# Tenth seven-product quad for column pairs 2 to 9, with new product orders, operand slot sizes, restored operands in the last output pair, and rehoused x, square and probability buffers

A Trainium2 kernel in Tile, reviewed for correctness before it was run.

## The reference

~~~python
import math
import jax
import jax.numpy as jnp
from jax import lax
import numpy as np
D_MODEL = 4096
BATCH = 1
SEQ = 256
DEPTH = 1
MIX_W = D_MODEL
HEAD_DIM = 128
ATTN_W = MIX_W // 2
CONV_W = MIX_W - ATTN_W
N_ATTN_HEADS = ATTN_W // HEAD_DIM
N_CONV_GROUPS = CONV_W // HEAD_DIM
BLOCK = 256
TOPK = 3
QCHUNK = 32
CONV_WIDTH = 3
NUM_BUCKETS = 32
MAX_DISTANCE = 128
EPS = 1e-6
PROJ_W = 4 * ATTN_W + 4 * CONV_W
kernel_name = "hymba_moba_shortconv_t5bias"
def rmsnorm(x, g):
    xf = x.astype(jnp.float32)
    y = xf * lax.rsqrt(jnp.mean(xf * xf, axis=-1, keepdims=True) + EPS)
    return (y * g.astype(jnp.float32)).astype(x.dtype)
def rel_bucket(dist):
    n = jnp.maximum(dist, 0)
    max_exact = NUM_BUCKETS // 2
    nf = jnp.maximum(n, 1).astype(jnp.float32)
    large = max_exact + (jnp.log(nf / max_exact) / math.log(MAX_DISTANCE / max_exact)
                         * (NUM_BUCKETS - max_exact)).astype(jnp.int32)
    large = jnp.minimum(large, NUM_BUCKETS - 1)
    return jnp.where(n < max_exact, n, large)
def moba_attention(q, k, v, rel_bias):
    B, S, H, Dh = q.shape
    nb = -(-S // BLOCK)
    s_pad = nb * BLOCK
    pad = ((0, 0), (0, s_pad - S), (0, 0), (0, 0))
    kp = jnp.pad(k, pad)
    vp = jnp.pad(v, pad)
    kb = kp.reshape(B, nb, BLOCK, H, Dh)
    vb = vp.reshape(B, nb, BLOCK, H, Dh)
    kmean = jnp.mean(kb.astype(jnp.float32), axis=2)
    pos = jnp.arange(S)
    qblk = pos // BLOCK
    gate = jnp.einsum('bshd,bnhd->bhsn', q.astype(jnp.float32), kmean)
    past = jnp.arange(nb)[None, :] < qblk[:, None]
    gate = jnp.where(past[None, None], gate, -jnp.inf)
    k_eff = min(TOPK, nb)
    _, sel = lax.top_k(gate, k_eff)
    valid = jnp.arange(k_eff)[None, :] < qblk[:, None]
    kbh = kb.transpose(0, 3, 1, 2, 4)
    vbh = vb.transpose(0, 3, 1, 2, 4)
    bias_tab = rel_bias.T.astype(jnp.float32)
    b_i = jnp.arange(B)[:, None, None, None]
    h_i = jnp.arange(H)[None, :, None, None]
    kin = jnp.arange(BLOCK)
    scale = Dh ** -0.5
    def chunk(c):
        start = c * QCHUNK
        qpos = start + jnp.arange(QCHUNK)
        q_c = lax.dynamic_slice_in_dim(q, start, QCHUNK, 1)
        sel_c = lax.dynamic_slice_in_dim(sel, start, QCHUNK, 2)
        val_c = lax.dynamic_slice_in_dim(valid, start, QCHUNK, 0)
        k_sel = kbh[b_i, h_i, sel_c]
        v_sel = vbh[b_i, h_i, sel_c]
        kpos = sel_c[..., None] * BLOCK + kin
        dist = qpos[None, None, :, None, None] - kpos
        bias_s = bias_tab[h_i[..., None], rel_bucket(dist)]
        l_sel = jnp.einsum('bqhd,bhqnkd->bhqnk', q_c, k_sel).astype(jnp.float32) * scale + bias_s
        l_sel = jnp.where(val_c[None, None, :, :, None], l_sel, -jnp.inf)
        own = start // BLOCK
        k_own = lax.dynamic_slice_in_dim(kp, own * BLOCK, BLOCK, 1)
        v_own = lax.dynamic_slice_in_dim(vp, own * BLOCK, BLOCK, 1)
        dist_o = qpos[:, None] - (own * BLOCK + kin)[None, :]
        bias_o = bias_tab[:, rel_bucket(dist_o)]
        l_own = jnp.einsum('bqhd,bkhd->bhqk', q_c, k_own).astype(jnp.float32) * scale + bias_o[None]
        l_own = jnp.where((dist_o >= 0)[None, None], l_own, -jnp.inf)
        logits = jnp.concatenate([l_sel.reshape(B, H, QCHUNK, k_eff * BLOCK), l_own], axis=-1)
        p = jax.nn.softmax(logits, axis=-1).astype(v.dtype)
        p_sel = p[..., :k_eff * BLOCK].reshape(B, H, QCHUNK, k_eff, BLOCK)
        p_own = p[..., k_eff * BLOCK:]
        return (jnp.einsum('bhqnk,bhqnkd->bqhd', p_sel, v_sel)
                + jnp.einsum('bhqk,bkhd->bqhd', p_own, v_own))
    out = lax.map(chunk, jnp.arange(S // QCHUNK))
    return jnp.moveaxis(out, 0, 1).reshape(B, S, H, Dh)
def short_conv(u, w):
    S = u.shape[1]
    up = jnp.pad(u, ((0, 0), (CONV_WIDTH - 1, 0), (0, 0)))
    y = up[:, 0:S] * w[0]
    for j in range(1, CONV_WIDTH):
        y = y + up[:, j:j + S] * w[j]
    return y
def setup_inputs(seed: int = 0) -> dict:
    key = jax.random.key(seed)
    ks = jax.random.split(key, 8)
    x = jax.random.normal(ks[0], (BATCH, SEQ, D_MODEL), jnp.float32)
    norm_gain = 1.0 + 0.02 * jax.random.normal(ks[1], (DEPTH, D_MODEL), jnp.float32)
    w_in = jax.random.normal(ks[2], (DEPTH, D_MODEL, PROJ_W), jnp.float32) * D_MODEL ** -0.5
    conv_w = jax.random.normal(ks[3], (DEPTH, CONV_WIDTH, CONV_W), jnp.float32) * CONV_WIDTH ** -0.5
    w_out = jax.random.normal(ks[4], (DEPTH, ATTN_W + CONV_W, D_MODEL), jnp.float32) * (ATTN_W + CONV_W) ** -0.5
    rel_bias = 0.5 * jax.random.normal(ks[5], (NUM_BUCKETS, N_ATTN_HEADS), jnp.float32)
    final_gain = 1.0 + 0.02 * jax.random.normal(ks[6], (D_MODEL,), jnp.float32)
    return {"x": x, "norm_gain": norm_gain, "w_in": w_in, "conv_w": conv_w,
            "w_out": w_out, "rel_bias": rel_bias, "final_gain": final_gain}
def reference(x, norm_gain, w_in, conv_w, w_out, rel_bias, final_gain):
    B, S, _ = x.shape
    split_at = [ATTN_W, 2 * ATTN_W, 3 * ATTN_W, 4 * ATTN_W,
                4 * ATTN_W + CONV_W, 4 * ATTN_W + 2 * CONV_W, 4 * ATTN_W + 3 * CONV_W]
    h = x
    for l in range(DEPTH):
        u = rmsnorm(h, norm_gain[l])
        proj = jnp.einsum('bsd,df->bsf', u, w_in[l])
        q, k, v, z_a, hc, b_gate, c_gate, z_c = jnp.split(proj, split_at, axis=-1)
        q = q.reshape(B, S, N_ATTN_HEADS, HEAD_DIM)
        k = k.reshape(B, S, N_ATTN_HEADS, HEAD_DIM)
        v = v.reshape(B, S, N_ATTN_HEADS, HEAD_DIM)
        attn = moba_attention(q, k, v, rel_bias).reshape(B, S, ATTN_W) * jax.nn.silu(z_a)
        conv = b_gate * short_conv(c_gate * hc, conv_w[l]) * jax.nn.silu(z_c)
        mixed = jnp.concatenate([attn, conv], axis=-1)
        h = h + jnp.einsum('bsf,fd->bsd', mixed, w_out[l])
    return rmsnorm(h, final_gain)
_drawn_inputs = setup_inputs
def setup_inputs(seed=0):
    import zlib
    import numpy as np
    out = dict(_drawn_inputs(seed))
    spreads = {}
    factors = {'norm_gain': 3.477, 'final_gain': 7.926, 'rel_bias': 5.913}
    for name, (base, spread) in spreads.items():
        noise = np.random.default_rng([zlib.crc32(name.encode()), seed]).standard_normal(out[name].shape)
        drawn = base * np.exp(spread * noise) if base else spread * noise
        out[name] = jnp.asarray(drawn.astype(out[name].dtype))
    for name, factor in factors.items():
        out[name] = (out[name] * factor).astype(out[name].dtype)
    return out
~~~

## The kernel before

This version passed the check below.

~~~python
from contextlib import ExitStack
import numpy as np
import concourse.bass as bass
import concourse.tile as tile
from concourse import mybir
from concourse._compat import with_exitstack
from concourse.masks import make_identity
F32 = mybir.dt.float32
F32R = mybir.dt.float32r
BF16 = mybir.dt.bfloat16
AF = mybir.ActivationFunctionType
ALU = mybir.AluOpType
AX = mybir.AxisListType
P = 128
S = 256
D = 4096
KT = D // P
NQ = KT // 2
H = 16
HG = 4
NDP = 4
EPS = 1e-6
SCALE = 128 ** -0.5
MASKED = -1e30
B = 512
QUAD = 4 * B
WARM = 10
PRE_FROM = 2
T1S = 8
T1_LEAD = 3
COPY = 32
T1_AT = 26
AHEAD = 2
PATS = {"7": "PSPSPSPSPSPSPSPP", "8": "PSPSSPSPSSPSPSPP", "n": "PSPSPSPSSPSPSPSP",
        "9": "PSPSSPSSPSSPSSPP", "m": "PSPSSPSPSSPSPSSP", "e": "PSPSPSPSPSPSSPPP", "f": "PSPSSPSPSSPSSPPP"}
KIND = "01999999" "99999999" "099e"
RING = 3
SLOT = 4
LO = 4
HI = 2
OUT_AT = (12, 18, 20, 26, 30, 40)
TS = (5, 7, 9, 11)
AHEAD_HI = 8
LEAD = 2
KEPT = 13
BUCKETS = 32
COPIES = 32
EDGES = [16, 19, 21, 24, 27, 31, 35, 40, 46, 52, 59, 67, 77, 87, 99, 113]
SEVEN = (0, 2, 4, 6, 8, 10, 12, 14, 11)
EIGHT = (1, 3, 5, 7, 9, 13, 15)
FIRST0 = (1, 3, 5, 7, 0, 9, 2, 8, 4, 10, 6, 12, 11, 14, 13, 15)
FIRST = (1, 3, 5, 7, 0, 9, 8, 2, 6, 4, 10, 11, 12, 13, 14, 15)
SECOND = (0, 11, 2, 4, 1, 6, 3, 8, 5, 10, 7, 12, 9, 14, 13, 15)
SWAP = {1: 2, 2: 1, 3: 5, 5: 3, 4: 6, 6: 4, 7: 8, 8: 7}
N_PAIRS = 16
PAIRS = [x for g in range(4) for x in (((0, 1), g), ((2, 3), g))]
PAIRS += [x for g in range(4) for x in (((4, 6), g), ((7, 5), g))]
def in_order(pattern, seven, eight):
    a, b = iter(seven), iter(eight)
    return tuple(next(a) if x == "S" else next(b) for x in pattern)
def of(pattern):
    n = pattern.count("S")
    return in_order(pattern, SEVEN[:n], EIGHT + SEVEN[n:]), set(SEVEN[:n])
ORDERS, SEVENS = zip(*([(FIRST0, {8, 10, 12, 14}), (SECOND, {4, 6, 8, 10, 12, 14})]
                       + [of(PATS[k]) for k in KIND[2:N_PAIRS]]
                       + [(FIRST, {8, 6, 10, 12, 14})] + [of(PATS[k]) for k in KIND[N_PAIRS + 1:]]))
BOTH = {q for q in range(NQ) for a, b in ((0, N_PAIRS), (N_PAIRS, N_PAIRS + NDP)) for p in range(a, b)
        if q in SEVENS[p] and any(q not in SEVENS[x] for x in range(p, b))}
SIZES = [8 if q in BOTH else 7 if any(q in x for x in SEVENS) else 4 for q in range(NQ)]
QUADS = [(p, i, q) for p, order in enumerate(ORDERS) for i, q in enumerate(order)]
PRE = [n for n, (p, i, q) in enumerate(QUADS) if q in SEVENS[p] and p >= PRE_FROM]
RAISE = {(1, 1): 4, (1, 3): 6, (1, 6): 0, (1, 8): 2, (1, 10): 11,
         (N_PAIRS, 6): 0, (N_PAIRS, 8): 2, (N_PAIRS, 10): 4, (N_PAIRS, 12): 11}
M_AT = {(15, 3): 1, (15, 5): 3, (15, 7): 5, (15, 8): 7, (15, 9): 0, (15, 10): 8, (15, 11): 9,
        (15, 13): 2, (15, 14): 6, (15, 15): 4, (16, 0): 10, (16, 2): 11, (16, 3): 12, (16, 5): 13,
        (16, 7): 14, (16, 9): 15}
@with_exitstack
def hymba_layer(ctx: ExitStack, tc: tile.TileContext, xT, xres, gain, w, convw, wout,
                relb, onehot, fgain, out):
    nc = tc.nc
    PSUM = bass.MemoryType.PSUM
    ps_ = ctx.enter_context(tc.tile_pool(name="ps", bufs=1, space=PSUM))
    dram = ctx.enter_context(tc.tile_pool(name="dram", bufs=1, space=bass.MemoryType.DRAM))
    const = ctx.enter_context(tc.tile_pool(name="const", bufs=1, side="left"))
    g_sb = const.tile([P, KT], F32, name="g_sb")
    ident = const.tile([P, P], F32, name="ident")
    make_identity(nc, ident)
    rT = const.tile([P, 2], F32, name="rT")
    rQ = const.tile([P, 2], F32, name="rQ")
    cw = const.tile([P, 16, 3], F32, name="cw")
    sx = const.tile([P, 2, NDP], F32, name="sx")
    ss = const.tile([P, 2, NDP + 1], F32, name="ss")
    const.tile([P, 8], F32, name="pad")
    bias_d = dram.tile([H, COPIES, 384], F32, name="bias_d")
    m_d = dram.tile([NQ, P, 4 * P], F32, name="m_d")
    kt = ctx.enter_context(tc.tile_pool(name="kt", bufs=1, side="left"))
    wp = ctx.enter_context(tc.tile_pool(name="wp", bufs=1, side="left"))
    ep = ctx.enter_context(tc.tile_pool(name="ep", bufs=1, side="left"))
    right = ExitStack()
    pool = right.enter_context(tc.tile_pool(name="attn", bufs=1, side="right"))
    cur = {"pool": pool, "p": 0}
    def bank(n):
        return ps_.tile([P, 512], F32, name=f"p{SWAP[n] if cur['p'] % 2 else n}")
    zero = pool.tile([P, 512], BF16, name="zero", tag="qk", bufs=2)
    nc.vector.memset(zero, 0.0)
    warm = bank(1)
    for _ in range(WARM):
        nc.tensor.matmul(warm, zero[:, :P], zero, start=True, stop=True)
    spare = const.tile([P, 2], F32, name="spare")
    nc.scalar.copy(spare, zero[:, :2])
    A = {}
    def g_at(q):
        return 7 if q in BOTH else 0
    def operands(q):
        A[q] = kt.tile([P, SIZES[q], 2, P], F32R, name=f"k{q}")
        return A[q]
    def sums_of(q, c):
        for dst, a, b, op in ((4, 0, 2, ALU.add), (5, 4, 1, ALU.subtract),
                              (6, 3, 5, ALU.subtract), (g_at(q), 0, 1, ALU.subtract)):
            nc.vector.tensor_tensor(c[:, dst], c[:, a], c[:, b], op)
    def parts(dst, c):
        nc.scalar.copy(dst[:, :, 0], c)
        nc.vector.tensor_tensor(dst[:, :, 1], c, dst[:, :, 0].bitcast(F32), ALU.subtract)
    def x_load(q):
        xr = pool.tile([P, 2, S], F32, name="xr", tag="pt", bufs=4)
        nc.sync.dma_start(xr, xT[q].rearrange("p (k t) -> p k t", k=2))
        return xr
    def x_scaled(q, xr):
        c = ep.tile([P, 8, P], F32, name="c", bufs=2)
        for j in range(2):
            nc.scalar.activation(c[:, 2 * j:2 * j + 2], xr[:, j].rearrange("p (a b) -> p a b", a=2),
                                 AF.Copy, scale=g_sb[:, 2 * q + j:2 * q + j + 1])
        return c
    def x_parts(q, xr):
        dst = operands(q)
        if q in SEVENS[0]:
            c = x_scaled(q, xr)
            sums_of(q, c)
            parts(dst, c[:, :SIZES[q]])
            return
        for j in range(2):
            d, xk = dst[:, 2 * j:2 * j + 2], xr[:, j].rearrange("p (a b) -> p a b", a=2)
            g = g_sb[:, 2 * q + j:2 * q + j + 1]
            nc.scalar.activation(d[:, :, 0], xk, AF.Copy, scale=g)
            nc.vector.scalar_tensor_tensor(d[:, :, 1], xk, g, d[:, :, 0].bitcast(F32),
                                           op0=ALU.mult, op1=ALU.subtract)
    def m_load(q):
        c = ep.tile([P, 8, P], F32, name="c", bufs=2)
        nc.sync.dma_start(c[:, :4], m_d[q].rearrange("p (a b) -> p a b", a=4))
        return c
    def m_parts(q, c):
        dst = operands(q)
        if q in SEVENS[N_PAIRS]:
            sums_of(q, c)
            parts(dst, c[:, :SIZES[q]])
        else:
            parts(dst[:, :4], c[:, :4])
    def made_up(q, c):
        sums_of(q, c)
        parts(A[q][:, 4:7], c[:, 4:7])
        parts(A[q][:, g_at(q):g_at(q) + 1], c[:, g_at(q):g_at(q) + 1])
    def squares(n):
        p, t = divmod(n, 2)
        xq = pool.tile([P, 2, B], F32, name="xq", tag="qk"[t]).rearrange("p n c -> p (n c)")
        nc.sync.dma_start(xq, xres[p][:, t * 2 * B:(t + 1) * 2 * B])
        nc.scalar.activation(xq, xq, AF.Square, accum_out=sx[:, t, p:p + 1])
    def rsqrt(dst, v, n):
        s = const.tile([P, n], F32, name="rs_s", tag=f"rs_s{n}")
        nc.scalar.activation(s, v, AF.Sqrt)
        nc.vector.reciprocal(dst, s)
        for i in range(n):
            nc.vector.scalar_tensor_tensor(s[:, i:i + 1], dst[:, i:i + 1], v[:, i:i + 1], s[:, i:i + 1],
                                           op0=ALU.mult, op1=ALU.add)
        nc.vector.reciprocal(dst, s)
    def token_scale():
        s2 = const.tile([P, 2], F32, name="s2x")
        nc.vector.tensor_reduce(s2, sx, axis=AX.X, op=ALU.add)
        nc.vector.tensor_scalar(s2, s2, 0.25 / D, 0.25 * EPS, op0=ALU.mult, op1=ALU.add)
        rsqrt(rT, s2, 2)
        nc.vector.tensor_scalar(rQ, rT, SCALE, None, op0=ALU.mult)
    def r_(t):
        return rT[:, t:t + 1]
    def bias_rows():
        tab = pool.tile([BUCKETS + 1, H], F32, name="tab", tag="lg", bufs=2)
        nc.vector.memset(tab, MASKED)
        nc.sync.dma_start(tab[:BUCKETS], relb)
        oh = pool.tile([BUCKETS + 1, 384], F32, name="oh", tag="bt", bufs=2)
        nc.sync.dma_start(oh, onehot)
        ps = bank(5)
        nc.tensor.matmul(ps[:H, :384], tab, oh, start=True, stop=True)
        row = pool.tile([H, 384], F32, name="row", tag="lg", bufs=2)
        nc.vector.tensor_copy(row, ps[:H, :384])
        return row
    def bias_store(row):
        nc.sync.dma_start(bias_d, row[:, None, :].to_broadcast([H, COPIES, 384]))
    V, Z, Q, K, QK, SM, PT, AM, BT, MT = [{} for _ in range(10)]
    def bias_load(h):
        if h >= H:
            return
        bt = BT[h] = pool.tile([P, 384], F32, name="bt", bufs=2)
        base = bias_d.offset + h * COPIES * 384
        for a in range(0, P, COPIES):
            for c0, c1, at in ((0, S, P - 1), (S, 384, S - 1)):
                nc.sync.dma_start(bt[a:a + COPIES, c0:c1],
                                  bass.AP(tensor=bias_d.tensor, offset=base + at - a,
                                          ap=[[383, COPIES], [1, c1 - c0]]))
    def turn(h, n):
        g, c = h // HG, (h % HG) * P
        ps = bank(n)
        for i, src in enumerate((Q, K)):
            for t in range(2):
                nc.tensor.transpose(ps[:, i * S + t * P:i * S + (t + 1) * P], src[g][:, t, c:c + P], ident)
        QK[h] = pool.tile([P, 512], F32, name="qk", bufs=2)
        nc.scalar.copy(QK[h], ps)
    def scores(h, n):
        qk, bt = QK.pop(h), BT.pop(h)
        ps = bank(n)
        nc.tensor.matmul(ps[:, :S], qk[:, P:S], qk[:, S:], start=True, stop=True)
        nc.tensor.matmul(ps[:, S:384], qk[:, :P], qk[:, S:384], start=True, stop=True)
        lg = pool.tile([P, 384], F32, name="lg", bufs=2)
        nc.vector.tensor_tensor(lg, ps[:, :384], bt, ALU.add)
        bias_load(h + 2)
        st = pool.tile([P, 6], F32, name="st", bufs=5)
        for i, (a, b) in enumerate(((0, S), (S, 384))):
            nc.vector.tensor_reduce(st[:, i:i + 1], lg[:, a:b], axis=AX.X, op=ALU.max, negate=True)
            nc.scalar.activation(lg[:, a:b], lg[:, a:b], AF.Exp, bias=st[:, i:i + 1],
                                 accum_out=st[:, 2 + i:3 + i])
        nc.vector.reciprocal(st[:, 4:6], st[:, 2:4])
        SM[h] = lg, st
    def probs(h, n):
        ps = bank(n)
        lg, st = SM[h]
        for j in range(3):
            nc.tensor.transpose(ps[:, j * P:(j + 1) * P], lg[:, j * P:(j + 1) * P], ident)
        PT[h] = pool.tile([P, 2 * S], F32, name="pt", bufs=4)[:, :384]
        nc.scalar.copy(PT[h], ps[:, :384])
    def values(h, n):
        g, c = h // HG, (h % HG) * P
        v, pt = V[g][:, :, c:c + P], PT.pop(h)
        st = SM.pop(h)[1]
        ps = bank(n)
        nc.tensor.matmul(ps[:, :P], pt[:, S:], v[:, 0], start=True, stop=True)
        nc.tensor.matmul(ps[:, P:S], pt[:, :P], v[:, 0], start=True, stop=False)
        nc.tensor.matmul(ps[:, P:S], pt[:, P:S], v[:, 1], start=False, stop=True)
        AM[h] = pool.tile([P, 2, P], F32, name="am", bufs=2)
        for t in range(2):
            nc.vector.scalar_tensor_tensor(AM[h][:, t], ps[:, t * P:(t + 1) * P], st[:, 5 - t:6 - t],
                                           Z[g][:, t, c:c + P], op0=ALU.mult, op1=ALU.mult)
    def m_tile(k):
        if k % 2 == 0:
            if k < H:
                t = ep.tile([P, 8, P], F32, name="c", bufs=2)[:, :4].rearrange("p (k a) c -> p k (a c)", k=2)
            else:
                t = cur["pool"].tile([P, 2, S], F32, name="mt", bufs=2)
            MT[k // 2] = t
        return MT[k // 2][:, k % 2]
    def m_store(k):
        if k % 2:
            nc.sync.dma_start(m_d[k // 2], MT.pop(k // 2).rearrange("p k t -> p (k t)"))
    def mixed(h, n):
        am = AM.pop(h)
        ps = bank(n)
        for t in range(2):
            nc.tensor.transpose(ps[:, t * P:(t + 1) * P], am[:, t], ident)
        nc.scalar.copy(m_tile(h), ps[:, :S])
        m_store(h)
    cv = {}
    right2 = ExitStack()
    def open_conv():
        right.close()
        cur["pool"] = right2.enter_context(tc.tile_pool(name="conv", bufs=1, side="right"))
        nc.sync.dma_start(cw, convw)
    def conv(k, n):
        j = (k % 4) * P
        s, b = cv["s"][:, :, j:j + P], cv["b"][:, :, j:j + P]
        ps = bank(n)
        for t in range(2):
            nc.tensor.transpose(ps[:, t * P:(t + 1) * P], s[:, t], ident)
        for t in range(2):
            nc.tensor.transpose(ps[:, S + t * P:S + (t + 1) * P], b[:, t], ident)
        y = cur["pool"].tile([P, S], F32, name="y", bufs=4)
        nc.scalar.activation(y, ps[:, :S], AF.Copy, scale=cw[:, k, 2:3])
        for i in (1, 2):
            nc.vector.scalar_tensor_tensor(y[:, i:], ps[:, :S - i], cw[:, k, 2 - i:3 - i], y[:, i:],
                                           op0=ALU.mult, op1=ALU.add)
        nc.vector.tensor_tensor(m_tile(16 + k), ps[:, S:], y, ALU.mult)
        m_store(16 + k)
    ENDS = ((3, 1, 1), (2, 1, 0), (4, 0, 0), (8, 0, 1))
    def early(acc):
        es = cur["es"] = ep.tile([P, 4, B], F32, name="es")
        nc.scalar.copy(es[:, 0], acc[1])
        nc.vector.tensor_tensor(es[:, 1], acc[6], es[:, 0], ALU.add)
        nc.vector.tensor_tensor(es[:, 2], acc[7], es[:, 1], ALU.add)
        nc.vector.tensor_tensor(es[:, 1::2], acc[5][:, None, :].to_broadcast([P, 2, B]), es[:, 1:3], ALU.subtract)
    def part(t, n):
        return cur["es"][:, 2 * (1 - t) + n]
    def scaled(e, r):
        nc.scalar.activation(e, e, AF.Copy, scale=r)
    def two_done(dsts, rows):
        for b_, t, n in ENDS:
            nc.vector.scalar_tensor_tensor(dsts[n][:, t], cur["acc"][b_], rows[n][:, t:t + 1], part(t, n),
                                           op0=ALU.mult, op1=ALU.add)
    def qk_end(g):
        Q[g], K[g] = (pool.tile([P, 2, B], F32, name=x) for x in "qk")
        two_done((Q[g], K[g]), (rQ, rT))
    def vz_end(g):
        V[g], Z[g] = (pool.tile([P, 2, B], F32, name=x, tag=y) for x, y in ("vq", "zk"))
        two_done((V[g], Z[g]), (rT, rT))
        nc.scalar.activation(Z[g], Z[g], AF.Silu)
    def hc_end(g):
        if g == 0:
            open_conv()
        h, s = cur["pool"].tile([P, 2, B], F32, name="ch", tag="hz"), cur["pool"].tile([P, 2, B], F32, name="s")
        cv["s"] = s
        two_done((h, s), (rT, rT))
        nc.vector.tensor_tensor(s, s, h, ALU.mult)
    def zb_end(g):
        z, b = cur["pool"].tile([P, 2, B], F32, name="cz", tag="hz"), cur["pool"].tile([P, 2, B], F32, name="b")
        cv["b"] = b
        two_done((z, b), (rT, rT))
        nc.scalar.activation(z, z, AF.Silu)
        nc.vector.tensor_tensor(b, b, z, ALU.mult)
    fin = {}
    def open_out():
        right2.close()
        fin["pool"] = ctx.enter_context(tc.tile_pool(name="fin", bufs=1, side="right"))
        fin["hg"] = fin["pool"].tile([P, 2, D], F32, name="hg")
        out_load(0)
    def out_load(p):
        nc.sync.dma_start(fin["hg"][:, :, 2 * p * B:2 * (p + 1) * B], xres[p].rearrange("p (t f) -> p t f", t=2))
    def gain_load(p):
        gf = fin["gf"] = ep.tile([P, 8, P], F32, name="c", bufs=2).rearrange("p n c -> p (n c)")
        nc.sync.dma_start(gf, bass.AP(tensor=fgain.tensor, offset=fgain.offset + p * 2 * B,
                                      ap=[[0, P], [1, 2 * B]]))
    def row_of(p, t):
        return fin["hg"][:, t, 2 * p * B:2 * (p + 1) * B]
    def pair_of(t):
        return cur["es"][:, 2 * (1 - t):2 * (2 - t)].rearrange("p n c -> p (n c)")
    def out_early(p, acc):
        early(acc)
        if p == NDP - 1:
            for t in (0, 1):
                added(p, t)
        gain_load(p)
    def out_end(p):
        for b_, t, n in ENDS:
            nc.vector.tensor_tensor(part(t, n), cur["acc"][b_], part(t, n), ALU.add)
    def added(p, t):
        nc.vector.tensor_tensor(row_of(p, t), row_of(p, t), pair_of(t), ALU.add)
    def squared(p, t):
        nc.scalar.activation(pair_of(t), row_of(p, t), AF.Square, accum_out=ss[:, t, p:p + 1])
    def gained(p, t):
        nc.vector.tensor_tensor(row_of(p, t), row_of(p, t), fin["gf"], ALU.mult)
    def last_end(t, acc_):
        n = acc_ in (3, 8)
        row = row_of(NDP - 1, t)[:, n * B:(n + 1) * B]
        nc.vector.tensor_tensor(row, cur["acc"][acc_], row, ALU.add)
        at = NDP - (acc_ in (3, 4))
        nc.scalar.activation(part(t, n), row, AF.Square, accum_out=ss[:, t, at:at + 1])
    def summed(t):
        s2 = fin["s", t] = const.tile([P, 2], F32, name="s2", bufs=2)
        nc.vector.tensor_reduce(s2[:, 1:], ss[:, t, :NDP], axis=AX.X, op=ALU.add)
        nc.vector.tensor_scalar(s2[:, 1:], s2[:, 1:], 0.25 / D, 0.25 * EPS, op0=ALU.mult, op1=ALU.add)
    def finish(t):
        s2, at = fin["s", t], NDP
        nc.vector.tensor_scalar(s2[:, :1], ss[:, t, at:at + 1], 0.25 / D, s2[:, 1:], op0=ALU.mult, op1=ALU.add)
        rf = const.tile([P, 1], F32, name="rf", bufs=2)
        rsqrt(rf, s2[:, :1], 1)
        for n, (a, b) in enumerate(((0, 512), (512, 1024), (1024, 2048), (2048, 3072), (3072, 4096))):
            row = fin["hg"][:, t, a:b]
            if n == 2:
                nc.scalar.activation(row, row, AF.Copy, scale=rf)
            elif n == 4:
                nc.vector.scalar_tensor_tensor(row, row, rf, fin["gf"], op0=ALU.mult, op1=ALU.mult)
            else:
                nc.vector.tensor_scalar(row, row, rf, None, op0=ALU.mult)
            nc.sync.dma_start(out[t * P:(t + 1) * P, a:b], row)
    quads = QUADS
    raws, xrs, halves, sums, kept_at = {}, {}, {}, {}, []
    t1_d = [dram.tile([COPY, P * B // COPY], F32, name=f"t1_{j}") for j in range(T1S)]
    t1s, t1_next = {}, [0]
    def source(n):
        return w[n] if n < w.shape[0] else wout[n - w.shape[0]]
    def parted(n):
        flat = source(n).rearrange("p c -> (p c)")
        return flat[:P * B].rearrange("(a c) -> a c", a=COPY), flat[P * B:].rearrange("(p c) -> p c", p=P)
    def by_rows(t1):
        return t1.rearrange("a (r c) -> (a r) c", c=B)
    def first_sum(n):
        t1 = t1s[n] = t1_d[PRE.index(n) % T1S]
        b12, rest = parted(n)
        nc.sync.dma_start(t1, b12)
        nc.gpsimd.dma_start(by_rows(t1), rest[:, :B], accum_op=ALU.add)
    def load(n):
        if n >= len(quads):
            return
        p, i, q = quads[n]
        raw = raws[n] = wp.tile([P, QUAD], F32, name="raw", bufs=AHEAD + 1)
        src = source(n)
        if p == 0:
            if i == 0:
                nc.scalar.dma_start(g_sb, gain)
                xr = xrs[q] = pool.tile([P, 2, S], F32, name="xr", tag="pt", bufs=4)
                nc.scalar.dma_start(xr[:, 1], xT[q][:, S:])
            else:
                xrs[q] = x_load(q)
        if n < LEAD:
            for j in range(4):
                nc.sync.dma_start(raw[:, j * B:(j + 1) * B], src[:, j * B:(j + 1) * B])
                if n == 0 and j == 0:
                    nc.sync.dma_start(xrs[q][:, 0], xT[q][:, :S])
        elif n in PRE:
            nc.sync.dma_start(raw[:, :B], by_rows(t1s.pop(n)))
            last = nc.sync.dma_start(raw[:, B:], parted(n)[1])
        else:
            last = nc.sync.dma_start(raw, src)
        if n >= T1_AT and len(t1s) < T1_LEAD and t1_next[0] < len(PRE):
            with tc.issue_after(last.ins):
                first_sum(PRE[t1_next[0]])
            t1_next[0] += 1
    def units_of(n):
        p, i, q = quads[n]
        if q in SEVENS[p]:
            return [(n, "raw", 0, (((4, 5),), ((1, 1),), ((6, 3),), ((3, 2),))),
                    (n, "sum", 0, (((5, 6),), ((g_at(q), 7),), ((2, 4),)))]
        a, b = (((1, 3), (0, 8)), ((1, 2), (0, 4))), (((3, 3), (2, 8)), ((3, 2), (2, 4)))
        if n < LEAD or p == N_PAIRS + NDP - 1 and i >= KEPT:
            return [(n, "raw", 0, a), (n, "raw", 2, b)]
        return [(n, "raw", 0, a + b)]
    units = [u for n in range(len(quads)) for u in units_of(n)]
    def split(u):
        n, kind, at, products = units[u]
        first = u == 0 or units[u - 1][0] != n
        p, i, q = quads[n]
        if first:
            load(n + AHEAD)
            if p == 0:
                x_parts(q, xrs.pop(q))
            if q in SEVENS[p]:
                raw = raws[n].rearrange("p (b c) -> p b c", b=4)
                k = sum(x in SEVENS[p] for x in ORDERS[p][:i])
                if k % 2 and N_PAIRS <= p < N_PAIRS + NDP - 1:
                    t = fin["hg"][:, 0, D - 3 * B:].rearrange("p (b c) -> p b c", b=3)
                else:
                    t = (cur["pool"] if k % 2 and p < N_PAIRS else wp).tile([P, 3, B], F32, name="sum")
                sums[n] = t
                if n not in PRE:
                    nc.vector.tensor_tensor(raw[:, 0], raw[:, 0], raw[:, 1], ALU.add)
                nc.vector.tensor_tensor(t[:, 0], raw[:, 0], raw[:, 2], ALU.subtract)
                nc.vector.tensor_tensor(t[:, 1:], raw[:, 1::2], t[:, :1].to_broadcast([P, 2, B]), ALU.subtract)
        src = raws[n] if kind == "raw" else sums[n].rearrange("p b c -> p (b c)")
        m = len(products) * B
        src = src[:, at * B:at * B + m]
        if p == N_PAIRS + NDP - 1 and i >= KEPT:
            spot = ORDERS[p][2 * len(kept_at):]
            kept_at.append(u)
            hi, lo = (kt.tile([P, SIZES[k], 2, P], F32R, name=f"k{k}")
                      .rearrange("p n h c -> p (n h c)") for k in spot[:2])
        else:
            hi = wp.tile([P, SLOT * B], F32R, name="hi", bufs=RING)
            lo = wp.tile([P, SLOT * B], F32R, name="lo", bufs=RING)
        step = B if n < LEAD else m if m < 4 * B else LO * B
        for a in range(0, m, step):
            half = step if step < 2 * HI * B else HI * B
            for b in range(a, a + step, half):
                nc.scalar.copy(hi[:, b:b + half], src[:, b:b + half])
            c = slice(a, a + step)
            nc.vector.tensor_tensor(lo[:, c], src[:, c], hi[:, c].bitcast(F32), ALU.subtract)
        halves[u] = hi, lo
    def tasks_of(p):
        t = {}
        def put(at, f, *a):
            t.setdefault(at, []).append((f, a))
        if p < 8 and p % 2:
            for at, f, j, n in ((4, turn, 0, 1), (5, turn, 1, 6), (7, scores, 0, 7), (8, scores, 1, 5),
                                (9, turn, 2, 1), (11, probs, 0, 6), (12, turn, 3, 7), (13, scores, 2, 5),
                                (14, probs, 1, 1), (15, scores, 3, 6)):
                put(at, f, p // 2 * HG + j, n)
        elif 2 <= p <= 8:
            for j, (at, banks) in enumerate(zip(((4, 8), (6, 10), (8, 12), (11, 14)),
                                                ((1, 7), (6, 1), (5, 5), (7, 6)))):
                for f, a_, n in zip((values, mixed), at, banks):
                    put(a_, f, (p - 2) // 2 * HG + j, n)
        elif p == N_PAIRS + 1:
            put(8, root_table)
        elif p in (10, 12, 14):
            for j in range(4):
                put(4 + 3 * j, conv, (p - 10) // 2 * 4 + j, (7, 5, 1, 6)[j])
        return t
    def heads_of(p):
        if p <= 8 and p % 2 == 0 and p:
            return {6: [(probs, (p // 2 * HG - 2, 1))], 7: [(probs, (p // 2 * HG - 1, 6))]}
        if p == N_PAIRS:
            t = {9 + 4 * j: [(conv, (12 + j, (1, 6, 7, 5)[j]))] for j in range(4)}
            t[23] = [(open_out, ())]
            return t
        if p > N_PAIRS:
            return {OUT_AT[j]: [(f, (p - N_PAIRS - 1, t))] for j, (f, t) in
                    enumerate((f, t) for f in (added, squared, gained) for t in (1, 0))}
        return {}
    def root_table():
        nc.scalar.activation(spare[:, :1], cur["es"][:, 0, :1], AF.Square)
        nc.scalar.activation(spare[:, 1:], spare[:, :1], AF.Sqrt)
    ENDERS = ([x for g in range(4) for x in ((qk_end, g), (vz_end, g))]
              + [x for g in range(4) for x in ((hc_end, g), (zb_end, g))])
    m_order = list(M_AT.values())
    m_raw = {}
    acc = {}
    for n in range(AHEAD):
        load(n)
    split(0)
    split(1)
    last_seven = [max(i for i, q in enumerate(o) if q in SEVENS[p]) for p, o in enumerate(ORDERS)]
    plan = {}
    for u, (n, kind, at, products) in enumerate(units):
        for pr in products:
            for a_, b_ in pr:
                plan.setdefault((quads[n][0], b_), []).append((u, a_))
    first_of = {pb: x[0] for pb, x in plan.items()}
    last_of = {pb: x[-1] for pb, x in plan.items()}
    def block(u, hi, lo, b0, a_, b_, what="hl"):
        p, i, q = quads[units[u][0]]
        h_, l_ = hi[:, b0 * B:(b0 + 1) * B], lo[:, b0 * B:(b0 + 1) * B]
        s0, s1 = first_of[p, b_] == (u, a_), last_of[p, b_] == (u, a_)
        if s0 and "h" in what:
            acc[b_] = bank(b_)
        a, b = A[q][:, a_, 0], A[q][:, a_, 1]
        if "h" in what:
            nc.tensor.matmul(acc[b_], a, h_, start=s0, stop=False)
            nc.tensor.matmul(acc[b_], b, h_, start=False, stop=False)
        if "l" in what:
            nc.tensor.matmul(acc[b_], a, l_, start=False, stop=s1)
    behind, tasks, kept, raised = None, {}, [], {}
    for u, (n, kind, at, products) in enumerate(units):
        p, i, q = quads[n]
        cur["p"] = p
        start_of_quad = u == 0 or units[u - 1][0] != n
        end_of_quad = u + 1 == len(units) or units[u + 1][0] != n
        early_now = end_of_quad and i == last_seven[p]
        if u + 2 < len(units) and not early_now:
            split(u + 2)
        if start_of_quad and i == 0:
            behind, tasks = 0, heads_of(p)
            if p > N_PAIRS and p != N_PAIRS + NDP - 2:
                out_load(p - N_PAIRS)
        hi, lo = halves.pop(u)
        late = u in kept_at
        if late:
            kept.append((u, hi, lo, products))
        todo = [(b0, a_, b_) for b0, pr in enumerate(products) for a_, b_ in pr
                if not (late and b_ in (3, 2))]
        g = AHEAD_HI if len(products) > 2 and not late else 1
        for j0 in range(0, len(todo), g):
            for x in todo[j0:j0 + g] if g > 1 else ():
                block(u, hi, lo, *x, what="h")
            for x in todo[j0:j0 + g]:
                block(u, hi, lo, *x, what="l" if g > 1 else "hl")
                if behind is not None:
                    behind += 1
                    for f, args in tasks.pop(behind, []):
                        f(*args)
        if not end_of_quad:
            continue
        if p == 0:
            if 4 <= i < 4 + 2 * NDP:
                squares(i - 4)
            if i == 0:
                row = bias_rows()
            if i == 12:
                token_scale()
        if p == 1 and i in (0, 4, 5):
            if i:
                bias_load(i - 4)
            else:
                bias_store(row)
        if i == last_seven[p]:
            assert not tasks
            behind, tasks = 0, tasks_of(p)
            if p < N_PAIRS:
                early(acc)
                rows = (rQ if p < 8 and p % 2 == 0 else rT, rT)
                for j, (_, t, c) in enumerate(ENDS):
                    tasks.setdefault(TS[j] if i < NQ - 2 else 4 + j, []).append((scaled, (part(t, c), rows[c][:, t:t + 1])))
            else:
                out_early(p - N_PAIRS, acc)
            split(u + 2)
        if (p, i) == (N_PAIRS + NDP - 2, NQ - 1):
            out_load(NDP - 2)
        if (p, i) in M_AT:
            if not m_raw:
                m_raw[M_AT[p, i]] = m_load(M_AT[p, i])
            at = m_order.pop(0)
            assert at == M_AT[p, i]
            m_parts(at, m_raw.pop(at))
            if m_order:
                m_raw[m_order[0]] = m_load(m_order[0])
        if (p, i + 1) in RAISE:
            q = RAISE[p, i + 1]
            raised[q] = x_load(q) if p < N_PAIRS else m_load(q)
        if (p, i) in RAISE:
            q = RAISE[p, i]
            made_up(q, x_scaled(q, raised.pop(q)) if p < N_PAIRS else raised.pop(q))
        if i == NQ - 1:
            assert not tasks, (p, tasks)
            cur["acc"] = dict(acc)
            if p < N_PAIRS:
                ENDERS[p][0](ENDERS[p][1])
            elif p < N_PAIRS + NDP - 1:
                out_end(p - N_PAIRS)
    last_end(0, 4)
    summed(0)
    last_end(0, 8)
    finish(0)
    for acc_ in (3, 2):
        for u, hi, lo, products in kept:
            for b0, pr in enumerate(products):
                for a_, b_ in pr:
                    if b_ == acc_:
                        block(u, hi, lo, b0, a_, b_)
        last_end(1, acc_)
        if acc_ == 3:
            summed(1)
    finish(1)
_OUTS = [((S, D), "float32")]
def _layout(x, norm_gain, w_in, conv_w, w_out, rel_bias, final_gain):
    def blocks(src, p, c1, c2):
        b1, b2 = src[:, :, c1:c1 + B], src[:, :, c2:c2 + B]
        made = []
        for i, q in enumerate(ORDERS[p]):
            first, rest = b2[2 * q], np.concatenate((b1[2 * q], b2[2 * q + 1], b1[2 * q + 1]), axis=1)
            if NQ * p + i in PRE:
                made.append(np.concatenate((first.reshape(-1), rest.reshape(-1))).reshape(P, QUAD))
            else:
                made.append(np.concatenate((first, rest), axis=1))
        return made
    w = w_in[0].reshape(KT, P, 4 * 4096)
    w_quads = []
    for p, ((c1, c2), g) in enumerate(PAIRS):
        w_quads += blocks(w, p, c1 * 2048 + g * B, c2 * 2048 + g * B)
    w_quads = np.stack(w_quads)
    wo = w_out[0].reshape(KT, P, D)
    wo_quads = []
    for p in range(NDP):
        wo_quads += blocks(wo, N_PAIRS + p, 2 * p * B, (2 * p + 1) * B)
    wo_quads = np.stack(wo_quads)
    dist = 255 - np.arange(384)
    bucket = np.where(dist < 0, BUCKETS,
                      np.where(dist < 16, dist, 15 + np.searchsorted(EDGES, dist, side="right")))
    onehot = (bucket[None, :] == np.arange(BUCKETS + 1)[:, None]).astype(np.float32)
    return {
        "xT": x[0].T.reshape(NQ, 2, P, S).transpose(0, 2, 1, 3).reshape(NQ, P, 2 * S),
        "xres": x[0].reshape(2, P, NDP, 2 * B).transpose(2, 1, 0, 3).reshape(NDP, P, 4 * B),
        "gain": norm_gain[0].reshape(KT, P).T,
        "w": w_quads,
        "convw": conv_w[0].reshape(3, 16, P).transpose(2, 1, 0),
        "wout": wo_quads,
        "relb": rel_bias,
        "onehot": onehot,
        "fgain": final_gain,
    }
def kernel(**inputs):
    import concourse.bacc as _bacc
    from concourse.bass_utils import run_bass_kernel_spmd as _run
    laid = _layout(**{k: np.asarray(v) for k, v in inputs.items()})
    nc = _bacc.Bacc("TRN2", target_bir_lowering=False, num_devices=1,
                    dynamic_dma_scratch_size=1024)
    arrays, args = {}, []
    for name, a in laid.items():
        a = np.ascontiguousarray(a)
        arrays[f"in_{name}_dram"] = a
        args.append(nc.dram_tensor(f"in_{name}_dram", a.shape, mybir.dt.from_np(a.dtype),
                                   kind="ExternalInput").ap())
    for i, (shape, dtype) in enumerate(_OUTS):
        dt = mybir.dt.from_np(np.dtype(dtype))
        args.append(nc.dram_tensor(f"out_{i}_dram", shape, dt, kind="ExternalOutput").ap())
    with tile.TileContext(nc) as tc:
        hymba_layer(tc, *args)
    r = _run(nc, [arrays], core_ids=[0])
    return r.results[0]["out_0_dram"][None]
~~~

## The change

The change lets ten of the sixteen K quads use the seven-product form in pairs 2 to 9, by adding quad 9 and a pattern "t". Quad 9 keeps both its raw block and its difference, while quads 14 and 11 no longer do. Their raw first block is reloaded from `m_d` in the last output pair through `BACK`. The SBUF this costs is recovered by moving the x loads to the q/k slots, the squares to `es`, and shrinking `pt` to 384 columns.

~~~diff
--- before.py
+++ after.py
@@ -31,10 +31,11 @@
 COPY = 32
 T1_AT = 26
 AHEAD = 2
 PATS = {"7": "PSPSPSPSPSPSPSPP", "8": "PSPSSPSPSSPSPSPP", "n": "PSPSPSPSSPSPSPSP",
-        "9": "PSPSSPSSPSSPSSPP", "m": "PSPSSPSPSSPSPSSP", "e": "PSPSPSPSPSPSSPPP", "f": "PSPSSPSPSSPSSPPP"}
-KIND = "01999999" "99999999" "099e"
+        "9": "PSPSSPSSPSSPSSPP", "m": "PSPSSPSPSSPSPSSP", "e": "PSPSPSPSPSPSSPPP", "f": "PSPSSPSPSSPSSPPP",
+        "t": "PSSPSSSPSSPSSSPP"}
+KIND = "01tttttt" "tt999999" "099e"
 RING = 3
 SLOT = 4
 LO = 4
 HI = 2
@@ -45,10 +46,10 @@
 KEPT = 13
 BUCKETS = 32
 COPIES = 32
 EDGES = [16, 19, 21, 24, 27, 31, 35, 40, 46, 52, 59, 67, 77, 87, 99, 113]
-SEVEN = (0, 2, 4, 6, 8, 10, 12, 14, 11)
-EIGHT = (1, 3, 5, 7, 9, 13, 15)
+SEVEN = (0, 2, 4, 6, 8, 10, 12, 14, 11, 9)
+EIGHT = (1, 3, 5, 7, 13, 15)
 FIRST0 = (1, 3, 5, 7, 0, 9, 2, 8, 4, 10, 6, 12, 11, 14, 13, 15)
 FIRST = (1, 3, 5, 7, 0, 9, 8, 2, 6, 4, 10, 11, 12, 13, 14, 15)
 SECOND = (0, 11, 2, 4, 1, 6, 3, 8, 5, 10, 7, 12, 9, 14, 13, 15)
 SWAP = {1: 2, 2: 1, 3: 5, 5: 3, 4: 6, 6: 4, 7: 8, 8: 7}
@@ -63,14 +64,18 @@
     return in_order(pattern, SEVEN[:n], EIGHT + SEVEN[n:]), set(SEVEN[:n])
 ORDERS, SEVENS = zip(*([(FIRST0, {8, 10, 12, 14}), (SECOND, {4, 6, 8, 10, 12, 14})]
                        + [of(PATS[k]) for k in KIND[2:N_PAIRS]]
                        + [(FIRST, {8, 6, 10, 12, 14})] + [of(PATS[k]) for k in KIND[N_PAIRS + 1:]]))
-BOTH = {q for q in range(NQ) for a, b in ((0, N_PAIRS), (N_PAIRS, N_PAIRS + NDP)) for p in range(a, b)
-        if q in SEVENS[p] and any(q not in SEVENS[x] for x in range(p, b))}
+BOTH = {q for q in range(NQ) for p in range(N_PAIRS)
+        if q in SEVENS[p] and any(q not in SEVENS[x] for x in range(p, N_PAIRS))}
+LAST = N_PAIRS + NDP - 1
+BACK = dict(zip(((LAST, 2), (LAST, 6)), (q for q in ORDERS[LAST] if q in SEVENS[LAST - 1] - SEVENS[LAST] - BOTH)))
+assert set(BACK.values()) | BOTH >= {q for p in range(N_PAIRS, LAST) for q in SEVENS[p] - SEVENS[LAST]}
+assert all(q in SEVENS[x] for q in BACK.values() for x in range(N_PAIRS + 1, LAST))
 SIZES = [8 if q in BOTH else 7 if any(q in x for x in SEVENS) else 4 for q in range(NQ)]
 QUADS = [(p, i, q) for p, order in enumerate(ORDERS) for i, q in enumerate(order)]
 PRE = [n for n, (p, i, q) in enumerate(QUADS) if q in SEVENS[p] and p >= PRE_FROM]
-RAISE = {(1, 1): 4, (1, 3): 6, (1, 6): 0, (1, 8): 2, (1, 10): 11,
+RAISE = {(1, 1): 4, (1, 3): 6, (1, 6): 0, (1, 8): 2, (1, 10): 11, (1, 12): 9,
          (N_PAIRS, 6): 0, (N_PAIRS, 8): 2, (N_PAIRS, 10): 4, (N_PAIRS, 12): 11}
 M_AT = {(15, 3): 1, (15, 5): 3, (15, 7): 5, (15, 8): 7, (15, 9): 0, (15, 10): 8, (15, 11): 9,
         (15, 13): 2, (15, 14): 6, (15, 15): 4, (16, 0): 10, (16, 2): 11, (16, 3): 12, (16, 5): 13,
         (16, 7): 14, (16, 9): 15}
@@ -120,12 +125,25 @@
             nc.vector.tensor_tensor(c[:, dst], c[:, a], c[:, b], op)
     def parts(dst, c):
         nc.scalar.copy(dst[:, :, 0], c)
         nc.vector.tensor_tensor(dst[:, :, 1], c, dst[:, :, 0].bitcast(F32), ALU.subtract)
-    def x_load(q):
-        xr = pool.tile([P, 2, S], F32, name="xr", tag="pt", bufs=4)
+    def x_tile(i):
+        if i % 2 == 0:
+            cur["xr"] = pool.tile([P, 2, 2, S], F32, name="xr", tag="qk"[i // 2 % 2])
+        return cur["xr"][:, i % 2]
+    def x_load(i, q):
+        xr = x_tile(i)
         nc.sync.dma_start(xr, xT[q].rearrange("p (k t) -> p k t", k=2))
         return xr
+    def x_again(q):
+        c = ep.tile([P, 8, P], F32, name="c", bufs=2)
+        nc.sync.dma_start(c[:, :4], xT[q].rearrange("p (a b) -> p a b", a=4))
+        return c
+    def scale_again(q, c):
+        for j in range(2):
+            x = c[:, 2 * j:2 * j + 2]
+            nc.scalar.activation(x, x, AF.Copy, scale=g_sb[:, 2 * q + j:2 * q + j + 1])
+        return c
     def x_scaled(q, xr):
         c = ep.tile([P, 8, P], F32, name="c", bufs=2)
         for j in range(2):
             nc.scalar.activation(c[:, 2 * j:2 * j + 2], xr[:, j].rearrange("p (a b) -> p a b", a=2),
@@ -160,9 +178,11 @@
         parts(A[q][:, 4:7], c[:, 4:7])
         parts(A[q][:, g_at(q):g_at(q) + 1], c[:, g_at(q):g_at(q) + 1])
     def squares(n):
         p, t = divmod(n, 2)
-        xq = pool.tile([P, 2, B], F32, name="xq", tag="qk"[t]).rearrange("p n c -> p (n c)")
+        if n == 0:
+            cur["xq"] = ep.tile([P, 4, B], F32, name="es")
+        xq = cur["xq"][:, 2 * t:2 * t + 2].rearrange("p n c -> p (n c)")
         nc.sync.dma_start(xq, xres[p][:, t * 2 * B:(t + 1) * 2 * B])
         nc.scalar.activation(xq, xq, AF.Square, accum_out=sx[:, t, p:p + 1])
     def rsqrt(dst, v, n):
         s = const.tile([P, n], F32, name="rs_s", tag=f"rs_s{n}")
@@ -231,9 +251,9 @@
         ps = bank(n)
         lg, st = SM[h]
         for j in range(3):
             nc.tensor.transpose(ps[:, j * P:(j + 1) * P], lg[:, j * P:(j + 1) * P], ident)
-        PT[h] = pool.tile([P, 2 * S], F32, name="pt", bufs=4)[:, :384]
+        PT[h] = pool.tile([P, 384], F32, name="pt", bufs=4)
         nc.scalar.copy(PT[h], ps[:, :384])
     def values(h, n):
         g, c = h // HG, (h % HG) * P
         v, pt = V[g][:, :, c:c + P], PT.pop(h)
@@ -399,12 +419,12 @@
         src = source(n)
         if p == 0:
             if i == 0:
                 nc.scalar.dma_start(g_sb, gain)
-                xr = xrs[q] = pool.tile([P, 2, S], F32, name="xr", tag="pt", bufs=4)
+                xr = xrs[q] = x_tile(i)
                 nc.scalar.dma_start(xr[:, 1], xT[q][:, S:])
             else:
-                xrs[q] = x_load(q)
+                xrs[q] = x_load(i, q)
         if n < LEAD:
             for j in range(4):
                 nc.sync.dma_start(raw[:, j * B:(j + 1) * B], src[:, j * B:(j + 1) * B])
                 if n == 0 and j == 0:
@@ -595,12 +615,16 @@
             if m_order:
                 m_raw[m_order[0]] = m_load(m_order[0])
         if (p, i + 1) in RAISE:
             q = RAISE[p, i + 1]
-            raised[q] = x_load(q) if p < N_PAIRS else m_load(q)
+            raised[q] = x_again(q) if p < N_PAIRS else m_load(q)
         if (p, i) in RAISE:
             q = RAISE[p, i]
-            made_up(q, x_scaled(q, raised.pop(q)) if p < N_PAIRS else raised.pop(q))
+            made_up(q, scale_again(q, raised.pop(q)) if p < N_PAIRS else raised.pop(q))
+        if (p, i + 1) in BACK:
+            raised[BACK[p, i + 1]] = m_load(BACK[p, i + 1])
+        if (p, i) in BACK:
+            parts(A[BACK[p, i]][:, :1], raised.pop(BACK[p, i])[:, :1])
         if i == NQ - 1:
             assert not tasks, (p, tasks)
             cur["acc"] = dict(acc)
             if p < N_PAIRS:
~~~

## The check

The check is the build for the chip, then a run in the instruction-level simulator with its race detector on. The run must end, and the outputs must be finite and agree with the reference within bounds. The ways it can end:

A. it passes
B. a data race: two accesses to the same memory (SBUF, PSUM or DRAM) that nothing orders, a PSUM bank conflict among them
C. a semaphore race: a wait that different increments can meet, or an increment or clear that is not ordered with a wait and can change what the wait sees
D. deadlock or hang: instructions wait on each other for ever, whether the build finds the cycle, the simulator stops, or the run times out
E. NaN or inf turns up in an output or on the way
F. wrong values: finite, but they differ from the reference by more than the check allows
G. a read of memory that was never written or still holds another tile's data, or an access out of bounds
H. the build refuses the kernel: no space, an operand or instruction that the hardware rules do not allow, or a check of the builder such as low-precision accumulation
I. the chip stops the program with an error

## The review, before the run

**Space.** `BOTH` goes from {14, 11} to {9}. `SIZES` then sums to 8 + 9·7 + 6·4 = 95 instead of 93, so `kt` grows by 2 KiB per partition. `pt` shrinks from 4 × 2 KiB to 4 × 1.5 KiB, which gives exactly 2 KiB back while the attn pool is open. The conv pool (about 26 KiB) and `hg` (32 KiB) stay under the attn pool's roughly 32.1 KiB. It fits wherever the old version did.

**x tiles.** `x_tile` puts two quads in one 4 KiB tile, alternating tags q and k, one slot each. `load(n+2)` for even n takes a slot whose last reader is `x_parts` of quad n−1, already issued by an earlier `split`. `Q[0]` and `K[0]` come after quad 15's `x_parts`. No cycle.

**Squares.** One `es` tile serves i = 4..11 and `early` takes the next at i = 13. The halves are reused in place and Tile orders DMA against activation. Safe.

**Ring `c` (2 slots).** In pair 1, each `x_again` load is used one quad later, and the RAISE positions 1, 3, 6, 8, 10, 12 are never adjacent. In pair 19, `gf` of pair 18 is last read at block 40, inside quad i = 5 (38 blocks before it, 45 after). Quad 14's `m_load` comes at the end of i = 1 and takes the free slot. Quad 11's comes at the end of i = 5. No deadlock.

**BACK.** The map is {(19,2): 14, (19,6): 11}. Both quads are seven-product in 17 and 18 and are read raw at i = 13 and 14 of pair 19. `parts(A[...][:, :1], ...)` restores slot 0 first. Both asserts hold.

**Sums, PRE and kept tiles.** Within each pair before 19, consecutive sevens alternate the two `sum` homes. `first_sum` stays three ahead of each PRE load. The kept spots 1,0,3,2,5,4,7,6,13,8,15,10 are finished before reuse and exclude 14, 11 and 9.

**Operand replacement for the output projection.** This is the place to trust least. `M_AT` is a hand-written table of when the x operand of a quad may be replaced by its M operand, and it was not changed. The orders were. Kind "9" now takes its P entries from `EIGHT + SEVEN[9:]` = (1,3,5,7,13,15,9), so pair 15 runs (1,0,3,2,4,5,6,8,7,10,12,13,14,11,15,9). Quad 9 moved from i = 11 to i = 15.

`M_AT` still contains `(15, 11): 9`. At the end of i = 11 in pair 15, `m_parts(9, ...)` calls `operands(9)`, which does `A[q] = kt.tile(...)` and fills slots 0..3 from `m_d[9]`. Four quads later, `block` looks up `A[q][:, a_, 0]` for q = 9 and multiplies pair 15's input-projection weights by mixed activations instead of scaled x.

The old x tile's last reader is then pair 14, so its slot releases normally and nothing deadlocks. Slots 0..3 of the new tile are written, and quad 9 is an eight-product quad there, so there is no unwritten read. `m_d[9]` was stored after pair 10's conv tasks, and Tile orders every access. The other `M_AT` entries follow their quad's use: 7 at i = 8, 0 at i = 1, and 13 and 15 are replaced only in pair 16. The only assert checks `m_order` against `M_AT`, not against `ORDERS`.

**Size of the error.** Pair 15 feeds `zb_end(3)`, so the z_c and b_gate blocks of 512 conv columns take a wrong one-sixteenth of the contraction. With the gain factor 3.477, projections are about 3.5, while conv features in `m_d[9]` are roughly 80. The wrong term is about 80 · 16/64 = 20, well above the correct 3.5. A quarter of the conv columns is wrong, and `wout` spreads this to every output column. Values remain finite.

Chances: A 2%, B 1%, C 0.5%, D 1.5%, E 1%, F 91%, G 1%, H 1.5%, I 0.5%.

Forecast: F

## The result

The version gave wrong values.

~~~text
output 0 (1, 256, 4096): relative error 1.366e+00 (under 2e-2 is asked for); farthest at (0, 223, 3112): 30.472557067871094 for -22.736419677734375
~~~

## The repair

A later version passed the same check. Against the failing version:

~~~diff
--- before.py
+++ after.py
@@ -48,7 +48,7 @@
 COPIES = 32
 EDGES = [16, 19, 21, 24, 27, 31, 35, 40, 46, 52, 59, 67, 77, 87, 99, 113]
 SEVEN = (0, 2, 4, 6, 8, 10, 12, 14, 11, 9)
-EIGHT = (1, 3, 5, 7, 13, 15)
+EIGHT = (1, 3, 5, 7, 9, 13, 15)
 FIRST0 = (1, 3, 5, 7, 0, 9, 2, 8, 4, 10, 6, 12, 11, 14, 13, 15)
 FIRST = (1, 3, 5, 7, 0, 9, 8, 2, 6, 4, 10, 11, 12, 13, 14, 15)
 SECOND = (0, 11, 2, 4, 1, 6, 3, 8, 5, 10, 7, 12, 9, 14, 13, 15)
@@ -60,8 +60,9 @@
     a, b = iter(seven), iter(eight)
     return tuple(next(a) if x == "S" else next(b) for x in pattern)
 def of(pattern):
-    n = pattern.count("S")
-    return in_order(pattern, SEVEN[:n], EIGHT + SEVEN[n:]), set(SEVEN[:n])
+    seven = SEVEN[:pattern.count("S")]
+    eight = dict.fromkeys(EIGHT + SEVEN[len(seven):])
+    return in_order(pattern, seven, [q for q in eight if q not in seven]), set(seven)
 ORDERS, SEVENS = zip(*([(FIRST0, {8, 10, 12, 14}), (SECOND, {4, 6, 8, 10, 12, 14})]
                        + [of(PATS[k]) for k in KIND[2:N_PAIRS]]
                        + [(FIRST, {8, 6, 10, 12, 14})] + [of(PATS[k]) for k in KIND[N_PAIRS + 1:]]))
@@ -201,29 +202,27 @@
     def r_(t):
         return rT[:, t:t + 1]
     def bias_rows():
-        tab = pool.tile([BUCKETS + 1, H], F32, name="tab", tag="lg", bufs=2)
+        tab = pool.tile([BUCKETS + 1, H], F32, name="tab", tag="pt", bufs=4)
         nc.vector.memset(tab, MASKED)
         nc.sync.dma_start(tab[:BUCKETS], relb)
-        oh = pool.tile([BUCKETS + 1, 384], F32, name="oh", tag="bt", bufs=2)
+        oh = pool.tile([BUCKETS + 1, 384], F32, name="oh", tag="pt", bufs=4)
         nc.sync.dma_start(oh, onehot)
         ps = bank(5)
         nc.tensor.matmul(ps[:H, :384], tab, oh, start=True, stop=True)
-        row = pool.tile([H, 384], F32, name="row", tag="lg", bufs=2)
+        row = pool.tile([H, 384], F32, name="row", tag="pt", bufs=4)
         nc.vector.tensor_copy(row, ps[:H, :384])
         return row
     def bias_store(row):
         nc.sync.dma_start(bias_d, row[:, None, :].to_broadcast([H, COPIES, 384]))
     V, Z, Q, K, QK, SM, PT, AM, BT, MT = [{} for _ in range(10)]
-    def bias_load(h):
-        if h >= H:
-            return
-        bt = BT[h] = pool.tile([P, 384], F32, name="bt", bufs=2)
-        base = bias_d.offset + h * COPIES * 384
-        for a in range(0, P, COPIES):
-            for c0, c1, at in ((0, S, P - 1), (S, 384, S - 1)):
-                nc.sync.dma_start(bt[a:a + COPIES, c0:c1],
-                                  bass.AP(tensor=bias_d.tensor, offset=base + at - a,
-                                          ap=[[383, COPIES], [1, c1 - c0]]))
+    def bias_load(g, n):
+        if n == 0:
+            BT[g] = pool.tile([P, HG, 384], F32, name="bt")
+        a, (c0, c1, at) = n // 2 * COPIES, ((0, S, P - 1), (S, 384, S - 1))[n % 2]
+        nc.sync.dma_start(BT[g][a:a + COPIES, :, c0:c1],
+                          bass.AP(tensor=bias_d.tensor,
+                                  offset=bias_d.offset + g * HG * COPIES * 384 + at - a,
+                                  ap=[[383, COPIES], [COPIES * 384, HG], [1, c1 - c0]]))
     def turn(h, n):
         g, c = h // HG, (h % HG) * P
         ps = bank(n)
@@ -233,23 +232,21 @@
         QK[h] = pool.tile([P, 512], F32, name="qk", bufs=2)
         nc.scalar.copy(QK[h], ps)
     def scores(h, n):
-        qk, bt = QK.pop(h), BT.pop(h)
+        qk, lg = QK.pop(h), BT[h // HG][:, h % HG]
         ps = bank(n)
         nc.tensor.matmul(ps[:, :S], qk[:, P:S], qk[:, S:], start=True, stop=True)
         nc.tensor.matmul(ps[:, S:384], qk[:, :P], qk[:, S:384], start=True, stop=True)
-        lg = pool.tile([P, 384], F32, name="lg", bufs=2)
-        nc.vector.tensor_tensor(lg, ps[:, :384], bt, ALU.add)
-        bias_load(h + 2)
+        nc.vector.tensor_tensor(lg, ps[:, :384], lg, ALU.add)
         st = pool.tile([P, 6], F32, name="st", bufs=5)
         for i, (a, b) in enumerate(((0, S), (S, 384))):
             nc.vector.tensor_reduce(st[:, i:i + 1], lg[:, a:b], axis=AX.X, op=ALU.max, negate=True)
             nc.scalar.activation(lg[:, a:b], lg[:, a:b], AF.Exp, bias=st[:, i:i + 1],
                                  accum_out=st[:, 2 + i:3 + i])
-        nc.vector.reciprocal(st[:, 4:6], st[:, 2:4])
         SM[h] = lg, st
     def probs(h, n):
         ps = bank(n)
         lg, st = SM[h]
+        nc.vector.reciprocal(st[:, 4:6], st[:, 2:4])
         for j in range(3):
             nc.tensor.transpose(ps[:, j * P:(j + 1) * P], lg[:, j * P:(j + 1) * P], ident)
         PT[h] = pool.tile([P, 384], F32, name="pt", bufs=4)
@@ -588,11 +585,10 @@
                 row = bias_rows()
             if i == 12:
                 token_scale()
-        if p == 1 and i in (0, 4, 5):
-            if i:
-                bias_load(i - 4)
-            else:
-                bias_store(row)
+        if (p, i) == (1, 0):
+            bias_store(row)
+        if p in (1, 2, 4, 6) and 4 <= i < 12:
+            bias_load(p // 2, i - 4)
         if i == last_seven[p]:
             assert not tasks
             behind, tasks = 0, tasks_of(p)
~~~

## Which parts matter

Each of these was run through the same check:

- only the part of the repair at lines 51 to 51 (from `EIGHT = (1, 3, 5, 7, 13, 15)`) of the failing version: was refused by the build ("AssertionError: (2, {10: [(<function hymba_layer.<locals>.mixed at 0x7f3ecf18c720>, (1, 1))], 12: [(<function hymba_layer.<locals>.mixed at 0x7f3ecf18c720>, (2, 5))], 11: [(<function hymba_layer.<locals>.values at 0x7f3ecf18c540>, (3, 7))], 14: [(<function hymba_layer.<locals>.mixed at 0x7f3ecf18c720>, (3, 6))]}) /   line 701, in kernel: hymba_layer(tc, *args) /   line 628, in hymba_layer: assert not tasks, (p, tasks)")
- only the part of the repair at lines 63 to 207 (from `n = pattern.count("S")`) of the failing version: gave wrong values, as before
- the repair without its part at lines 51 to 51 (from `EIGHT = (1, 3, 5, 7, 13, 15)`) of the failing version: gave wrong values, as before
- the repair without its part at lines 63 to 207 (from `n = pattern.count("S")`) of the failing version: was refused by the build ("AssertionError: In a pool, same tags must have the same bufs, align_bytes and offset, but bufs 1 != 2 or align_bytes 32 != 32 or offset None != None for bt /   line 696, in kernel: hymba_layer(tc, *args) /   line 590, in hymba_layer: bias_load(p // 2, i - 4)")

## Why

**The fault.** A hand-written schedule and a computed order stopped agreeing. The change rewrote `EIGHT` to `(1, 3, 5, 7, 13, 15)` and put 9 at the end of `SEVEN`. It left `M_AT`, which holds `(15, 11): 9`, as it was.

Pair 15 is still kind "9". In `PSPSSPSSPSSPSSPP` the P places are i = 0, 2, 5, 8, 11, 14, 15.

- Before the change they received `EIGHT` = 1, 3, 5, 7, 9, 13, 15, so quad 9 ran at i = 11.
- After it, `EIGHT + SEVEN[n:]` with n = 9 is 1, 3, 5, 7, 13, 15, 9. Quad 13 runs at i = 11 and quad 9 at i = 15.

At the end of i = 11, `m_parts(9, ...)` calls `operands(9)`. That rebinds `A[9]` to a new tile and fills slots 0 to 3 from `m_d[9]`. At i = 15, `block` reads `A[q][:, a_, 0]` for q = 9 and multiplies input-projection weights by mixed activations instead of scaled x.

Those 256 of 4096 contraction rows are wrong for all of pair 15. `zb_end(3)` therefore produces wrong z_c and b_gate for 512 conv columns, and `wout` spreads them to every output column. By the review's rough sizes, the wrong term is about 20 where the correct projection is about 3.5, and two such factors are multiplied. By those sizes the output would be nearly unrelated to the reference, for which a relative error near 1.41 would be expected if the check's error is a ratio of norms. The tool reports 1.366, with the farthest element of opposite sign.

Every access is ordered and every byte read was written, so nothing else objects first. The assert `at == M_AT[p, i]` compares the table only with itself.

**The cure.** Two edits belong together.

- `EIGHT = (1, 3, 5, 7, 9, 13, 15)` puts quad 9 back at i = 11 in kind "9", so `M_AT` is true again.
- The new `of` drops from the P list any quad that is a seven in that pattern, and drops duplicates.

The runs of parts bear this out. The repair without line 51 still gave wrong values, so this repair needs line 51.

Line 51 alone was refused. With the old `of`, kind "t" listed 9 among both S and P: 9 landed at i = 14, 13 at i = 15, and 15 was lost. `last_seven` became 14, only the eight blocks of quad 13 followed, and the tasks at 10, 11, 12 and 14 were left over. These are the ones in the assertion for pair 2.

Lines 63 to 207 alone gave wrong values. Without 9 in `EIGHT`, the new `of` yields the same orders as the old one.

This is a cure, since the right operand is multiplied again.

**Unrelated lines.** The grouped `bias_load`, the in-place logits, the moved reciprocal and the "pt" tags have nothing to do with quad 9. The refusal without lines 63 to 207 comes only from `oh` keeping tag "bt" with `bufs=2` beside the new single-buffer `bt`. It says nothing about `of`.

**Not settled.** Line 51 with only the `of` edit was not run, so the runs do not show that the bias changes could be left out. No intermediate value was printed.

## On a chip

The fault would do the same harm on a chip. The instructions, correctly ordered, load the wrong matrix into quad 9's operand before its last use, and nothing in that depends on the simulator. This rests on the code; no run on a chip is shown.

## The review in hindsight

The review forecast F and named the cause that the repair confirms. The deciding step was to write out pair 15's order from the new constants: "Quad 9 moved from i = 11 to i = 15". It then set that beside the unchanged `(15, 11): 9`.

It also asked why no other failure would come first. The old tile's last reader is in pair 14, slots 0 to 3 of the new tile are written, and the eight-product form reads only those. That closed the deadlock and unwritten-read cases and left wrong values.

The estimate of 20 against 3.5 indicated that the error would not hide under the bound.

Its clearance of the new `BACK` table, the `c` ring and the x and square buffers agrees with the passing version, which keeps them. No real flaw stands out.

## What to carry to other kernels

When a list that generates an order is edited, recompute every order derived from it and compare each hand-written table of positions with the result, including tables the change does not touch. A buffer rebound under the same key can be replaced too early without a race or an unwritten read, as here, and then the fault shows in the values. An assert that compares a table with a copy of itself proves nothing about when the buffers are read; compare it with the order in which each buffer is last read. An element moved from one list to another needs the code that joins the lists checked for changed positions, omission and duplication: here a changed position gave wrong values, and restoring the element alone listed quad 9 twice, dropped quad 15 and was refused by the build.
